# A change to a kernel

A Trainium2 kernel in raw Bass. Each change is traced through the code before it is run; then its result is given, and at the end why.

## The inputs

From the reference program:

~~~python
D_MODEL = 1024
BATCH = 1
SEQ = 1024
DEPTH = 1
GRID_W = 64
CTX_LEN = 256
EPS = 1e-6
ROPE_THETA = 10000.0
Q_BLOCK = 128
BRANCH_WIDTH = D_MODEL // 2
N_BRANCH = 3
DA_HEADS = 4
DA_V_DIM = BRANCH_WIDTH // DA_HEADS
DA_QK_DIM = DA_V_DIM // 2
POOL_WINDOWS = (2, 4, 8, 16)
POOL_GROUPS = 4
POOL_GROUP = BRANCH_WIDTH // POOL_GROUPS
WA_HEAD_DIM = 64
WA_HEADS = BRANCH_WIDTH // WA_HEAD_DIM
WA_KV_HEADS = 2
WA_GROUP = WA_HEADS // WA_KV_HEADS
WA_WINDOW = 128
WA_BLOCK = 128
D_FF = ((8 * D_MODEL + 3 * 256 - 1) // (3 * 256)) * 256
IN_SPLITS = (
    DA_HEADS * 2 * DA_QK_DIM,
    DA_HEADS * 2 * DA_QK_DIM,
    DA_HEADS * DA_V_DIM,
    BRANCH_WIDTH,
    WA_HEADS * WA_HEAD_DIM,
    WA_KV_HEADS * WA_HEAD_DIM,
    WA_KV_HEADS * WA_HEAD_DIM,
    N_BRANCH * D_MODEL,
)
kernel_name = 'hybrid_diffattn_pool_swa_adaln_block'
_drawn_inputs = setup_inputs
def setup_inputs(seed: int = 0) -> dict:
    key = jax.random.key(seed)
    ks = jax.random.split(key, 17)
    def nrm(k, shape, s):
        return jax.random.normal(k, shape, jnp.float32) * s
    return {
        'x': nrm(ks[0], (BATCH, SEQ, D_MODEL), 1.0),
        'c': nrm(ks[1], (BATCH, D_MODEL), 1.0),
        'ctx': nrm(ks[2], (BATCH, CTX_LEN, D_MODEL), 1.0),
        'c_ctx': nrm(ks[3], (D_MODEL,), 1.0),
        'w_ada': nrm(ks[4], (DEPTH, D_MODEL, 6 * D_MODEL), 0.5 * D_MODEL ** -0.5),
        'b_ada': nrm(ks[5], (DEPTH, 6 * D_MODEL), 0.02),
        'norm_g': 1.0 + nrm(ks[6], (DEPTH, 4, D_MODEL), 0.02),
        'w_in': nrm(ks[7], (DEPTH, D_MODEL, IN_WIDTH), D_MODEL ** -0.5),
        'da_lambda': nrm(ks[8], (DEPTH, 4, DA_QK_DIM), 0.1),
        'da_subln_g': 1.0 + nrm(ks[9], (DEPTH, DA_V_DIM), 0.02),
        'pool_w': nrm(ks[10], (DEPTH, POOL_GROUPS, POOL_GROUP, POOL_GROUP), POOL_GROUP ** -0.5),
        'pool_scale': 1.0 + nrm(ks[11], (DEPTH, BRANCH_WIDTH), 0.02),
        'wa_sink': nrm(ks[12], (DEPTH, WA_HEADS), 0.5),
        'w_branch': nrm(ks[13], (DEPTH, N_BRANCH, BRANCH_WIDTH, D_MODEL), BRANCH_WIDTH ** -0.5),
        'w_out': nrm(ks[14], (DEPTH, D_MODEL, D_MODEL), D_MODEL ** -0.5),
        'w_ffn_in': nrm(ks[15], (DEPTH, D_MODEL, 2 * D_FF), D_MODEL ** -0.5),
        'w_ffn_out': nrm(ks[16], (DEPTH, D_FF, D_MODEL), D_FF ** -0.5),
    }
def setup_inputs(seed=0):
    import zlib
    import numpy as np
    out = dict(_drawn_inputs(seed))
    spreads = {}
    factors = {'norm_g': 4.145, 'da_lambda': 5.024, 'da_subln_g': 8.0, 'pool_scale': 8.0, 'wa_sink': 8.0}
    for name, (base, spread) in spreads.items():
        noise = np.random.default_rng([zlib.crc32(name.encode()), seed]).standard_normal(out[name].shape)
        drawn = base * np.exp(spread * noise) if base else spread * noise
        out[name] = jnp.asarray(drawn.astype(out[name].dtype))
    for name, factor in factors.items():
        out[name] = (out[name] * factor).astype(out[name].dtype)
    return out
~~~

## The kernel

This version passes the check below. Parts that the changes do not touch are left out, as marked.

~~~python
import math
from contextlib import ExitStack
import numpy as np
import concourse.bass as bass
from concourse import mybir
F32 = mybir.dt.float32
F32R = mybir.dt.float32r
ALU = mybir.AluOpType
ACT = mybir.ActivationFunctionType
AX = mybir.AxisListType
P = 128
D = 1024
SEQ = 1024
CTX = 256
TOK = SEQ + CTX
KC = D // P
TL = SEQ // P
TT = TOK // P
HALF = 512
NH = SEQ // HALF
GRID_W = 64
# ... lines 22 to 30 left out
BC = BW // P
POOL_WINDOWS = (2, 4, 8, 16)
D_FF = ((8 * D + 3 * 256 - 1) // (3 * 256)) * 256
# ... lines 34 to 37 left out
GW = 3 * P
# ... lines 39 to 44 left out
class Chain:
    def __init__(self, eng, sem, base=0):
        self.eng, self.sem, self.base, self.n = eng, sem, base, 0
    def did(self, ins):
        ins.then_inc(self.sem, 1)
        self.n += 1
    def settle(self):
        self.eng.wait_ge(self.sem, self.base + self.n)
    def link(self, ins):
        self.did(ins)
# ... lines 55 to 68 stand in the diff
        ada_b = sb("ada_b", [P, 48])
        norm_g = sb("norm_g", [P, 4, KC])
        mod = sb("mod", [P, 2 * KC, 2])
        A = sb("A", [P, KC, 2])
        lamv = sb("lamv", [P, 4, HD])
        lamp = sb("lamp", [P, 2, HD])
        lamd = sb("lamd", [P, 4])
# ... lines 76 to 85 stand in the diff
        @block.sync
        def _(sp):
            for dst, src in ((cond, io["cT"]), (ada_b, io["b_adaT"]), (norm_g, io["norm_gT"]), (ident, io["ident"]),
                             (sub_g, io["sub_g"])):
                sp.dma_start(dst[:], src).then_inc(small_in, 16)
            sp.dma_start(lamv[:].rearrange("p a b -> p (a b)"),
                         io["da_lambda"].to_broadcast([P, 4 * HD])).then_inc(small_in, 16)
            xv = io["x"].rearrange("(t p) d -> p t d", p=P)
            cv = io["ctx"].rearrange("(t p) d -> p t d", p=P)
# ... lines 95 to 115 stand in the diff
                    pe.wait_ge(full_ready, u - 3)
                for j, t in enumerate(CH[c]):
                    mm = pe.transpose(banks[u % 4][:, j * P:(j + 1) * P], xt[:, t, k * P:(k + 1) * P], ident[:])
                mm.then_inc(turned, 1)
        @block.scalar
        def _(act):
            act.wait_ge(small_in, 96)
            act.activation(econd[:], cond[:], ACT.Exp, scale=-1.0).then_inc(e_ready, 1)
            act.wait_ge(lam_dots, 1)
            act.activation(lamd[:, 2:4], lamd[:, 0:2], ACT.Exp).then_inc(lam_exp, 1)
            for t in range(TT):
                if t in (0, 4, 8):
                    act.wait_ge(x_in[t // 4], 16)
                if t:
                    act.wait_ge(sq_done, t)
                act.activation(junk[:], xt[:, t, :], ACT.Square, accum_out=ss[:, t:t + 1]).then_inc(sq_done, 1)
                if t == CH[t // 4][-1]:
                    act.wait_ge(mean_ready, t // 4 + 1)
                    act.activation(rs[:, t // 4 * 4:t + 1], ss[:, t // 4 * 4:t + 1], ACT.Sqrt).then_inc(rs_ready, 1)
            act.wait_ge(ab_ready, 2)
# ... lines 136 to 146 stand in the diff
            v.wait_ge(small_in, 96)
            v.wait_ge(e_ready, 1)
            ch.link(v.tensor_scalar(econd[:], econd[:], 1.0, None, ALU.add))
            ch.link(v.reciprocal(econd[:], econd[:]))
            v.tensor_tensor(silu[:].rearrange("p k c -> p c k"), cond[:], econd[:], ALU.mult).then_inc(silu_ready, 1)
            ch.link(v.tensor_tensor(keep["silu_x"][:], cond[:, 0, :], econd[:, 0, :], ALU.mult))
            for i in range(2):
                ins = v.tensor_tensor_reduce(out=lamp[:, i, :], in0=lamv[:, 2 * i, :], in1=lamv[:, 2 * i + 1, :],
                                             scale=1.0, scalar=0.0, op0=ALU.mult, op1=ALU.add,
# ... lines 156 to 158 left out
            ch.did(v.scalar_tensor_tensor(out=neg_lam[:], in0=lamd[:, 3:4], scalar=-LAM_INIT, in1=lamd[:, 2:3],
                                          op0=ALU.add, op1=ALU.subtract))
            ch.link(v.tensor_scalar(sub_g[:], sub_g[:], 1.0 - LAM_INIT, None, ALU.mult))
            for c in range(3):
                a, b = CH[c][0], CH[c][-1] + 1
                v.wait_ge(sq_done, b)
                v.tensor_scalar(ss[:, a:b], ss[:, a:b], 1.0 / D, EPS, ALU.mult, ALU.add).then_inc(mean_ready, 1)
                v.wait_ge(rs_ready, c + 1)
# ... lines 167 to 175 stand in the diff
                                       op0=ALU.add, op1=ALU.mult).then_inc(ab_ready, 1)
# ... lines 177 to 190 stand in the diff
        raw = [sb(f"raw{j}", [P, GW]) for j in range(2)]
        rot = sb("rot", [P, UNITS, HD])
# ... lines 193 to 199 stand in the diff
        st_out, v_out = [sem(f"pj_st_out{j}") for j in range(2)], [sem(f"pj_v_out{j}") for j in range(2)]
        def content(kind, t):
            if kind == "q":
                return 0, 6, False
# ... lines 204 to 207 left out
        LAST = 2
# ... lines 209 to 211 left out
            return (it * 2 + j) * (TT // 2) + t // 2
        CR = 2
        block = ctx.enter_context(nc.Block())
        @block.sync
# ... lines 216 to 223 stand in the diff
                        sp.wait_ge(w_lo_ready, (it * 2 + j + 1) * KC)
                        sp.dma_start(w_raw[j][:], io["w_tok"][it * 2 + j + 2]).then_inc(w_in[j], 16)
                    for t in range(tiles(kind)):
                        col, units, has_v = content(kind, t)
                        skip = 4 - units if kind == "kv" else 0
                        if has_v:
                            sp.wait_ge(raw_ready, item(it, j, t) + 1 + 4)
                            sp.dma_start(io["vals"][it * 2 + j, t], raw[t % 2][:, 2 * P:GW]).then_inc(v_out[t % 2], 16)
# ... lines 232 to 234 left out
            with sp.Fori(0, LAST) as it:
                turn(it, LOOP_KINDS, lambda j: io["stacks_da"][it * 2 + j], True)
            turn(LAST, LAST_KINDS, lambda j: io["stacks_wa"][4 * j:4 * j + 4 + 2 * j], False)
            for s in range(2):
                sp.wait_ge(st_out[s], 16 * (uses(LAST, 1, TL) + 1))
                sp.wait_ge(v_out[s], 16 * (uses(LAST, 1, 0) + 1))
        @block.tensor
        def _(pe):
            def accumulate(it, j, t, kind):
                col, units, has_v = content(kind, t)
# ... lines 245 to 250 stand in the diff
            def turn_units(it, j, t, kind):
                col, units, has_v = content(kind, t)
                pe.wait_ge(cut_ready, item(it, j, t) + 1 + CR)
                pe.wait_ge(st_ready, item(it, j, t) + 1)
                for u in range(units):
                    mm = pe.transpose(banks[4 + 2 * (t % 2) + u // 4][:, (u % 4) * P:(u % 4 + 1) * P],
                                      cut[t % 2][:, u, :, :].rearrange("p a d -> p (a d)").bitcast(F32), ident[:])
                mm.then_inc(turned, 1)
# ... lines 259 to 266 stand in the diff
                        turn_units(it, jj, tt, kk)
                turn_units(it, j, t, kind)
            pe.sem_inc(turned, CR)
            with pe.Fori(0, LAST) as it:
                turn(it, LOOP_KINDS)
            turn(LAST, LAST_KINDS)
        @block.scalar
        def _(act):
            def weight_hi(group, slot, k, landed):
                act.wait_ge(w_in[slot], landed)
                act.activation(w_hi[slot][:, k, :], w_raw[slot][:, k, :], ACT.Copy).then_inc(w_hi_ready, 1)
            def copy_units(it, j, t, kind):
                col, units, has_v = content(kind, t)
                act.wait_ge(turned, item(it, j, t) + 1 + CR)
# ... lines 281 to 288 left out
            def turn(it, kinds, more):
                todo = [(j, t, kind) for j, kind in enumerate(kinds) for t in range(tiles(kind))]
                for i, (j, t, kind) in enumerate(todo):
# ... lines 292 to 295 left out
                    act.activation(raw[t % 2][:, col:GW], banks[(2 * j + t) % 4][:, col:GW], ACT.Copy).then_inc(raw_ready, 1)
# ... lines 297 to 305 left out
                act.sem_inc(st_out[s], 16)
                act.sem_inc(v_out[s], 16)
            for k in range(KC):
                weight_hi(0, 0, k, 16)
# ... lines 310 to 325 stand in the diff
                col, units, has_v = content(kind, t)
                src, c = raw[t % 2], cut[t % 2]
                v.wait_ge(raw_ready, item(it, j, t) + 1 + 4)
                v.wait_ge(turned, item(it, j, t) + 1)
                x = src[:, col:col + units * HD].rearrange("p (u d) -> p u d", d=HD)
                if t < TL:
# ... lines 332 to 334 left out
                    ch.did(v.tensor_tensor(rot[:, 0:units, :], x, cs, ALU.mult))
                    ch.did(v.tensor_tensor(swp[:, 0:units, 0:HD:2], x[:, :, 1:HD:2], sn[:, :, 0:HD:2], ALU.mult))
                    ch.link(v.tensor_tensor(swp[:, 0:units, 1:HD:2], x[:, :, 0:HD:2], sn[:, :, 1:HD:2], ALU.mult))
                    x = rot[:, 0:units, :]
                    ch.link(v.tensor_tensor(x, x, swp[:, 0:units, :], ALU.add))
                ch.did(v.tensor_copy(c[:, 0:units, 0, :], x))
                ch.settle()
                v.tensor_tensor(c[:, 0:units, 1, :], x, c[:, 0:units, 0, :].bitcast(F32), ALU.subtract)\
# ... lines 343 to 348 stand in the diff
                for j, kind in enumerate(kinds):
                    for t in range(tiles(kind)):
                        cut_tile(ch, it, j, t, kind)
                return ch.n
            with v.Fori(0, LAST) as it:
                assert turn(it, LOOP_KINDS) == OWN
            turn(LAST, LAST_KINDS)
# ... lines 356 to 361 left out
        mm = pe.matmul(out, sl, mh, start=False, stop=last)
    return mm
def features(nc, sem, banks, io, keep):
    h_hi, h_lo, psum = keep["h_hi"], keep["h_lo"], keep["psum"]
# ... lines 366 to 371 left out
    PIECES = 4 * D // AC
    A_TURNS = PIECES // 4
    with ExitStack() as ctx:
        sb = lambda n, s, d=F32: ctx.enter_context(nc.sbuf_tensor(n, s, d))
        w_raw = [sb(f"f_raw{j}", [P, KC, P]) for j in range(2)]
        w_hi = [sb(f"f_hi{j}", [P, KC, P], F32R) for j in range(2)]
        w_lo = [sb(f"f_lo{j}", [P, KC, P], F32R) for j in range(2)]
        gst = [sb(f"gst{j}", [P, HALF]) for j in range(2)]
# ... lines 380 to 393 left out
        w_in, piece_in = [sem(f"ft_w_in{j}") for j in range(2)], [sem(f"ft_piece_in{j}") for j in range(2)]
        w_hi_ready, w_lo_ready, acc_done, taken = sem("ft_w_hi"), sem("ft_w_lo"), sem("ft_acc"), sem("ft_taken")
# ... lines 396 to 401 left out
        block = ctx.enter_context(nc.Block())
        @block.sync
        def _(sp):
            for j in range(2):
                sp.dma_start(w_raw[j][:], io["w_feat"][j]).then_inc(w_in[j], 16)
            for dst, src in ((pw, io["pool_w"]), (pscale, io["pool_scaleT"]), (badaT, io["b_adaT"]), (ngT, io["norm_gT"])):
                sp.dma_start(dst[:], src).then_inc(small_in, 16)
            def load_w(f, slot):
                sp.wait_ge(w_lo_ready, f - 1)
                sp.dma_start(w_raw[slot][:], io["w_feat"][f]).then_inc(w_in[slot], 16)
            def load_piece(q, slot):
                sp.wait_ge(piece_used, q + 1)
                sp.dma_start(piece[slot][:], io["w_ada"].rearrange("(k p) n -> p k n", p=P)
                             .rearrange("p k (a n) -> a p k n", n=AC)[2 * D // AC + q]).then_inc(piece_in[slot], 16)
            def store_gate(f):
                for n in range(NH):
                    sp.wait_ge(gst_ready, (f - G) * NH + n + 1)
                    sp.dma_start(gates[f - G][:, n * HALF:(n + 1) * HALF], gst[n][:]).then_inc(gst_out[n], 16)
# ... lines 420 to 445 left out
            for i in range(2):
                if i:
                    sp.wait_ge(row_used, 1)
                sp.dma_start(brow[:], io["b_ada"][0:1, (2 + 3 * i) * D:(3 + 3 * i) * D].to_broadcast([P, D])).then_inc(row_in, 16)
                sp.dma_start(grow[:], io["norm_g"][1 + 2 * i:2 + 2 * i, :].to_broadcast([P, D])).then_inc(row_in, 16)
# ... lines 451 to 456 left out
        def _(pe):
            def tile(f, slot):
                pe.wait_ge(w_lo_ready, f + 1)
# ... lines 460 to 496 left out
        def _(act):
            def weight_hi(f, slot, landed):
                act.wait_ge(w_in[slot], landed)
                act.wait_ge(acc_done, f + 1)
                act.activation(w_hi[slot][:], w_raw[slot][:], ACT.Copy).then_inc(w_hi_ready, 1)
# ... lines 502 to 536 left out
        def _(pool):
            with pool.Fori(0, TILES // 2) as it:
                for j in range(2):
                    pool.wait_ge(w_hi_ready, it * 2 + j + 1)
                    nc.gpsimd.tensor_tensor(w_lo[j][:], w_raw[j][:], w_hi[j][:].bitcast(F32),
                                            ALU.subtract).then_inc(w_lo_ready, 1)
        @block.vector
        def _(v):
# ... lines 545 to 551 left out
            v.tensor_tensor(pw_lo[:], pw[:], pw_hi[:].bitcast(F32), ALU.subtract).then_inc(pw_ready, 1)
            for g, w in enumerate(POOL_WINDOWS):
# ... lines 554 to 569 left out
                v.tensor_tensor(pl_lo[:], other[:, 0:SEQ], pl_hi[:].bitcast(F32), ALU.subtract).then_inc(pooled, 1)
# ... lines 571 to 575 left out
            with v.Fori(0, A_TURNS) as it:
                own = Chain(v, dve, it * (4 * (KC - 1)) + n0)
                for q in range(4):
# ... lines 579 to 581 left out
                    for k in range(1, KC):
                        ins = v.scalar_tensor_tensor(out=out, in0=piece[q % 2][:, k, :], scalar=silu_x[:, k:k + 1], in1=out,
# ... lines 584 to 600 left out
def diff(nc, sem, banks, io, keep):
    psum, ident, neg_lam, o, ss = keep["psum"], keep["ident"], keep["neg_lam"], keep["o"], keep["o_ss"]
# ... lines 603 to 605 left out
    with ExitStack() as ctx:
        sb = lambda n, s, d=F32: ctx.enter_context(nc.sbuf_tensor(n, s, d))
# ... lines 608 to 623 left out
        turned, free = ([sem(f"da_{n}{b}") for b in range(2)] for n in ("turned", "free"))
# ... lines 625 to 628 left out
        def slot(it, i, what):
            n = 3 * (i - LAG_TURN) + RING.index(what)
            return n % 2, it * USES + n // 2
        block = ctx.enter_context(nc.Block())
        @block.sync
        def _(sp):
            def load_head(h):
                j = h % 2
                src = io["stacks_da"][h]
                for dst, s in ((q_st[j][:], src[0:2, :, 0:SEQ]), (k_st[j][:], src[2:4])):
                    sp.dma_start(dst.bitcast(F32), s.rearrange("s p n -> p s n")).then_inc(head_in[j], 16)
                for a0, b0 in ((0, HD), (HD, 0)):
                    sp.dma_start(k_sw[j][a0:a0 + HD].bitcast(F32),
                                 src[2:4, b0:b0 + HD].rearrange("s p n -> p s n")).then_inc(head_in[j], 16)
                sp.dma_start(val[j][:], io["vals"][h].rearrange("t p n -> p t n")).then_inc(head_in[j], 16)
            load_head(0)
            load_head(1)
            for j in range(2):
                sp.wait_ge(av_done, TL * (j + 1))
                load_head(2 + j)
# ... lines 649 to 784 left out
def window(nc, sem, banks, io, keep):
    psum, ident, y_hi, y_lo = keep["psum"], keep["ident"], keep["y_hi"], keep["y_lo"]
    o_da, ss, sub_g = keep["o"], keep["o_ss"], keep["sub_g"]
    UN = 2 * TL
# ... lines 789 to 791 left out
    with ExitStack() as ctx:
        sb = lambda n, s, d=F32: ctx.enter_context(nc.sbuf_tensor(n, s, d))
# ... lines 794 to 811 left out
        turned, free = ([sem(f"wa_{n}{b}") for b in range(4)] for n in ("turned", "free"))
# ... lines 813 to 830 left out
        def slot(kv, what, u, part=0):
            n = ring[what, u, part]
            return n % 4, kv * PER_BANK + n // 4
        block = ctx.enter_context(nc.Block())
# ... lines 835 to 932 left out
        def _(act):
# ... lines 934 to 963 left out
            for g in range(GROUPS):
                act.wait_ge(da_turned, g + 1)
                act.activation(y_hi[0][:, g // NH, g % NH * HALF:(g % NH + 1) * HALF], banks[g % 4], ACT.Copy,
                               scale=sub_g[:, 0:1]).then_inc(ya_hi_ready, 1)
# ... lines 968 to 982 left out
        def _(pool):
            for n in range(BC):
                pool.wait_ge(yb_hi_ready, n + 1)
                nc.gpsimd.tensor_tensor(y_lo[1][:, n, :], y_in[n % 2][:], y_hi[1][:, n, :].bitcast(F32),
                                        ALU.subtract).then_inc(yb_lo_ready, 1)
# ... lines 988 to 1074 left out
def merge(nc, sem, banks, io, keep):
    y_hi, y_lo, m = keep["y_hi"], keep["y_lo"], keep["m"]
    psum = keep["psum"]
    WN = 3 * BC * P
    with ExitStack() as ctx:
        sb = lambda n, s, d=F32: ctx.enter_context(nc.sbuf_tensor(n, s, d))
        w_raw = [sb(f"b_raw{j}", [P, 3, BC, P]) for j in range(2)]
        w_hi = [sb(f"b_hi{j}", [P, 3, BC, P], F32R) for j in range(2)]
        w_lo = [sb(f"b_lo{j}", [P, 3, BC, P], F32R) for j in range(2)]
        g = [sb(f"b_g{j}", [P, 3, SEQ]) for j in range(2)]
        tmp = sb("b_tmp", [P, SEQ])
        w_in, g_in = [sem(f"mg_w_in{j}") for j in range(2)], [sem(f"mg_g_in{j}") for j in range(2)]
        w_hi_ready, w_lo_ready, acc_done, m_ready, taken, dve = (sem(f"mg_{n}") for n in
# ... lines 1088 to 1090 left out
        block = ctx.enter_context(nc.Block())
        @block.sync
        def _(sp):
            def load(i, j):
                sp.dma_start(w_raw[j][:], io["w_br"][i]).then_inc(w_in[j], 16)
                sp.dma_start(g[j][:], gates[i]).then_inc(g_in[j], 16)
            load(0, 0)
            load(1, 1)
            with sp.Fori(0, TURNS - 1) as it:
                for j in range(2):
                    sp.wait_ge(w_lo_ready, it * 2 + j + 1)
                    sp.wait_ge(m_ready, it * 2 + j + 1)
                    load(it * 2 + j + 2, j)
        @block.tensor
        def _(pe):
            def tile(t, j, phase):
                pe.wait_ge(w_lo_ready, t + 1)
                for i in range(3):
                    r = (3 * phase + i) % 4
                    pe.wait_ge(taken, t * 3 + i + 1)
                    for k in range(BC):
                        mm = wide_product(pe, [banks[2 * r + n] for n in range(NH)],
                                          (w_hi[j][:, i, k, :], w_lo[j][:, i, k, :]),
                                          [(y_hi[i][:, k, n * HALF:(n + 1) * HALF], y_lo[i][:, k, n * HALF:(n + 1) * HALF])
                                           for n in range(NH)], k == 0, k == BC - 1)
                    mm.then_inc(acc_done, 1)
            with pe.Fori(0, TURNS // 2) as it:
                for q in range(4):
                    tile(it * 4 + q, q % 2, q)
        @block.scalar
        def _(act):
            with act.Fori(0, TURNS) as it:
                for j in range(2):
                    act.wait_ge(w_in[j], it * 16 + 16)
                    act.wait_ge(acc_done, (it * 2 + j) * 3 + 1)
                    act.activation(w_hi[j][:], w_raw[j][:], ACT.Copy).then_inc(w_hi_ready, 1)
        @block.gpsimd
        def _(pool):
            with pool.Fori(0, TURNS) as it:
                for j in range(2):
                    pool.wait_ge(w_hi_ready, it * 2 + j + 1)
                    nc.gpsimd.tensor_tensor(w_lo[j][:], w_raw[j][:], w_hi[j][:].bitcast(F32),
                                            ALU.subtract).then_inc(w_lo_ready, 1)
        @block.vector
        def _(v):
# ... lines 1136 to 1138 left out
            with v.Fori(0, TURNS // 2) as it:
                ch = Chain(v, dve, it * OWN)
                for q in range(4):
# ... lines 1142 to 1144 left out
                    for i in range(3):
                        r = (3 * q + i) % 4
                        v.wait_ge(acc_done, t * 3 + i + 8)
                        ins = v.tensor_tensor(out if i == 0 else tmp[:], psum[:, 2 * r * HALF:2 * (r + 1) * HALF],
# ... lines 1149 to 1157 left out
def residual(nc, sem, banks, io, keep):
    psum, ident, m, h_hi, h_lo = keep["psum"], keep["ident"], keep["m"], keep["h2_hi"], keep["h2_lo"]
    A2, B2, row = keep["A2"], keep["B2"], keep["gate_row"][0]
    with ExitStack() as ctx:
        sb = lambda n, s, d=F32: ctx.enter_context(nc.sbuf_tensor(n, s, d))
        w_raw = [sb(f"o_raw{j}", [P, D]) for j in range(2)]
        w_hi, w_lo = sb("o_hi", [P, KC, D], F32R), sb("o_lo", [P, KC, D], F32R)
# ... lines 1165 to 1167 left out
        full = sb("o_full", [P, KC, P])
        ss, rs = sb("o_ss", [P, 2, 2]), sb("o_rs", [P, 2, 2])
        w_in, x_in, x_out = ([sem(f"rs_{n}{j}") for j in range(2)] for n in ("w_in", "x_in", "x_out"))
        w_hi_ready, w_lo_ready, m_hi_ready, m_lo_ready = (sem(f"rs_{n}") for n in ("w_hi", "w_lo", "m_hi", "m_lo"))
        acc_done, ss_ready, mean_ready, root_ready, taken = (sem(f"rs_{n}") for n in ("acc", "ss", "mean", "root", "taken"))
        x_ready, xn_ready, turned, full_ready, h_ready, dve = (sem(f"rs_{n}") for n in ("x", "xn", "turned", "full", "h", "dve"))
        block = ctx.enter_context(nc.Block())
        @block.sync
        def _(sp):
            for k in range(KC):
                if k >= 2:
                    sp.wait_ge(w_lo_ready, k - 1)
                sp.dma_start(w_raw[k % 2][:], io["w_out"][k * P:(k + 1) * P, :]).then_inc(w_in[k % 2], 16)
            for t in range(TL):
                if t >= 2:
                    sp.wait_ge(x_out[t % 2], 16 * (t // 2))
                    sp.wait_ge(xn_ready, t - 1)
                sp.dma_start(x[t % 2][:], io["x"][t * P:(t + 1) * P, :]).then_inc(x_in[t % 2], 16)
                if t:
                    sp.wait_ge(x_ready, t)
                    sp.dma_start(io["x_mid"][t - 1], x[(t - 1) % 2][:]).then_inc(x_out[(t - 1) % 2], 16)
            sp.wait_ge(x_ready, TL)
            sp.dma_start(io["x_mid"][TL - 1], x[(TL - 1) % 2][:]).then_inc(x_out[(TL - 1) % 2], 16)
            for j in range(2):
                sp.wait_ge(x_out[j], 16 * TL // 2)
# ... lines 1193 to 1250 left out
        def _(pool):
            def cut_m(t):
                pool.wait_ge(m_hi_ready, t + 1)
                nc.gpsimd.tensor_tensor(m_lo[t % 2][:], m[:, :, t * P:(t + 1) * P], m_hi[t % 2][:].bitcast(F32),
                                        ALU.subtract).then_inc(m_lo_ready, 1)
            for t in range(TL):
                cut_m(t)
        @block.vector
        def _(v):
# ... lines 1260 to 1263 left out
            for t in range(TL):
# ... lines 1265 to 1285 left out
                v.tensor_tensor(h_lo[at], full[:], h_hi[at].bitcast(F32), ALU.subtract).then_inc(h_ready, 1)
def ffn_in(nc, sem, banks, io, keep):
    psum, h_hi, h_lo, f = keep["psum"], keep["h2_hi"], keep["h2_lo"], keep["f"]
    DEPTH = 4
    TURNS = 2 * FC // DEPTH
    with ExitStack() as ctx:
        sb = lambda n, s, d=F32: ctx.enter_context(nc.sbuf_tensor(n, s, d))
        w_raw = [sb(f"i_raw{j}", [P, KC, P]) for j in range(2)]
        w_hi = [sb(f"i_hi{j}", [P, KC, P], F32R) for j in range(2)]
        w_lo = [sb(f"i_lo{j}", [P, KC, P], F32R) for j in range(2)]
        act_g = [sb(f"i_act{j}", [P, HALF]) for j in range(2)]
        w_in = [sem(f"fi_w_in{j}") for j in range(2)]
        w_hi_ready, w_lo_ready, acc_done, silu_ready, f_ready = (sem(f"fi_{n}") for n in ("w_hi", "w_lo", "acc", "silu", "f"))
        w_ff = io["w_ff"]
        block = ctx.enter_context(nc.Block())
        @block.sync
        def _(sp):
            for j in range(2):
                sp.dma_start(w_raw[j][:], w_ff[0, j]).then_inc(w_in[j], 16)
            with sp.Fori(1, FC) as m:
                for j in range(2):
                    sp.wait_ge(w_lo_ready, m * 2 + j - 1)
                    sp.dma_start(w_raw[j][:], w_ff[m, j]).then_inc(w_in[j], 16)
        @block.tensor
        def _(pe):
            with pe.Fori(0, TURNS) as it:
                for b in range(DEPTH):
                    pe.wait_ge(w_lo_ready, it * DEPTH + b + 1)
                    if b % 2 == 0:
                        pe.wait_ge(f_ready, it * DEPTH + b + 1)
                    for k in range(KC):
                        mm = wide_product(pe, [banks[2 * b + n] for n in range(NH)],
                                          (w_hi[b % 2][:, k, :], w_lo[b % 2][:, k, :]),
                                          [(h_hi[:, k, n * HALF:(n + 1) * HALF], h_lo[:, k, n * HALF:(n + 1) * HALF])
                                           for n in range(NH)], k == 0, k == KC - 1)
                    mm.then_inc(acc_done, 1)
        @block.scalar
        def _(act):
            def weight_hi(b, slot, landed):
                act.wait_ge(w_in[slot], landed)
                act.wait_ge(acc_done, b + 1)
                act.activation(w_hi[slot][:], w_raw[slot][:], ACT.Copy).then_inc(w_hi_ready, 1)
            def silu(it, b):
                act.wait_ge(acc_done, it * DEPTH + b + 3)
                for n in range(NH):
                    act.wait_ge(f_ready, it * DEPTH + b + n + 3)
                    act.activation(act_g[n][:], banks[2 * b + n], ACT.Silu).then_inc(silu_ready, 1)
            def turn(it, more):
                for b in range(DEPTH):
                    if b % 2 == 0:
                        silu(it, b)
                    if b < 2 or more:
                        weight_hi(it * DEPTH + b + 2, b % 2, (it * 2 + b // 2 + 1) * 16 + 16)
            weight_hi(0, 0, 16)
            weight_hi(1, 1, 16)
            with act.Fori(0, TURNS - 1) as it:
                turn(it, True)
            turn(TURNS - 1, False)
        @block.gpsimd
        def _(pool):
            with pool.Fori(0, FC) as m:
                for j in range(2):
                    pool.wait_ge(w_hi_ready, m * 2 + j + 1)
                    nc.gpsimd.tensor_tensor(w_lo[j][:], w_raw[j][:], w_hi[j][:].bitcast(F32),
                                            ALU.subtract).then_inc(w_lo_ready, 1)
        @block.vector
        def _(v):
            v.sem_inc(f_ready, 4)
            v.sem_inc(acc_done, 2)
            with v.Fori(0, TURNS) as it:
                for b in range(1, DEPTH, 2):
                    v.wait_ge(acc_done, it * DEPTH + b + 3)
                    for n in range(NH):
                        v.wait_ge(silu_ready, it * DEPTH + b + n)
                        v.tensor_tensor(f[:, it * 2 + b // 2, n * HALF:(n + 1) * HALF], banks[2 * b + n], act_g[n][:],
                                        ALU.mult).then_inc(f_ready, 1)
def ffn_out(nc, sem, banks, io, keep):
    psum, f, row = keep["psum"], keep["f"], keep["gate_row"][1]
    T = 4
    with ExitStack() as ctx:
        sb = lambda n, s, d=F32: ctx.enter_context(nc.sbuf_tensor(n, s, d))
        w_raw = [sb(f"u_raw{j}", [P, D]) for j in range(2)]
        w_hi, w_lo = ([sb(f"u_{n}{j}", [P, D], F32R) for j in range(2)] for n in ("hi", "lo"))
# ... lines 1369 to 1373 left out
        w_in, x_in = [sem(f"fo_w_in{j}") for j in range(2)], sem("fo_x_in")
        w_hi_ready, w_lo_ready, f_hi_ready, f_lo_ready, acc_k, acc_done = (
            sem(f"fo_{n}") for n in ("w_hi", "w_lo", "f_hi", "f_lo", "acc_k", "acc"))
# ... lines 1377 to 1379 left out
        block = ctx.enter_context(nc.Block())
        @block.sync
        def _(sp):
            w_out = io["w_ffn_out"].rearrange("(k p) n -> k p n", p=P)
            def load_x(c):
                for t in range(T):
                    sp.dma_start(x[t][:], io["x_mid"][c * T + t]).then_inc(x_in, 16)
            load_x(0)
            for j in range(2):
                sp.dma_start(w_raw[j][:], w_out[j]).then_inc(w_in[j], 16)
            for c in range(NH):
                with sp.Fori(0, FC // 2 - 1) as it:
                    for j in range(2):
                        sp.wait_ge(w_lo_ready, it * 2 + (j + c * FC + 1))
                        sp.dma_start(w_raw[j][:], w_out[it * 2 + j + 2]).then_inc(w_in[j], 16)
                if c + 1 < NH:
                    for j in range(2):
                        sp.wait_ge(w_lo_ready, c * FC + FC - 1 + j)
                        sp.dma_start(w_raw[j][:], w_out[j]).then_inc(w_in[j], 16)
# ... lines 1399 to 1405 left out
        def _(pe):
            def chunk(step, j, first, last):
                pe.wait_ge(w_lo_ready, step + 1)
# ... lines 1409 to 1430 left out
        def _(act):
            def cut(step, c, k, j, landed):
                act.wait_ge(w_in[j], landed)
# ... lines 1434 to 1436 left out
                act.activation(w_hi[j][:], w_raw[j][:], ACT.Copy).then_inc(w_hi_ready, 1)
                act.activation(f_hi[j][:], f[:, k, c * HALF:(c + 1) * HALF], ACT.Copy).then_inc(f_hi_ready, 1)
            def copy_out(c):
                for t in range(T):
# ... lines 1441 to 1443 left out
                    act.activation(y[t][:], psum[:, 2 * t * HALF:2 * (t + 1) * HALF], ACT.Copy).then_inc(y_copied, 1)
# ... lines 1445 to 1467 left out
        def _(pool):
            for c in range(NH):
                with pool.Fori(0, FC // 2) as it:
                    for j in range(2):
                        pool.wait_ge(f_hi_ready, it * 2 + (c * FC + j + 1))
                        nc.gpsimd.tensor_tensor(f_lo[j][:], f[:, it * 2 + j, c * HALF:(c + 1) * HALF], f_hi[j][:].bitcast(F32),
                                                ALU.subtract).then_inc(f_lo_ready, 1)
        @block.vector
        def _(v):
            def weight_lo(step, j):
                v.wait_ge(w_hi_ready, step + 1)
                v.tensor_tensor(w_lo[j][:], w_raw[j][:], w_hi[j][:].bitcast(F32), ALU.subtract).then_inc(w_lo_ready, 1)
            ch = Chain(v, dve)
            for k in range(2):
                weight_lo(k, k)
            for c in range(NH):
                with v.Fori(1, FC // 2) as it:
                    for j in range(2):
                        weight_lo(it * 2 + (c * FC + j), j)
                if c + 1 < NH:
                    for k in range(2):
                        weight_lo((c + 1) * FC + k, k)
                v.wait_ge(ss_ready, T * (c + 1))
                v.tensor_scalar(ss[:], ss[:], 1.0 / D, EPS, ALU.mult, ALU.add).then_inc(mean_ready, 1)
                v.wait_ge(root_ready, c + 1)
                ch.link(v.reciprocal(ss[:], ss[:]))
                v.wait_ge(x_in, 16 * T * (c + 1))
                for t in range(T):
                    ch.link(v.scalar_tensor_tensor(out=y[t][:], in0=y[t][:], scalar=ss[:, t:t + 1], in1=row[:], op0=ALU.mult,
                                                   op1=ALU.mult))
                    v.tensor_tensor(y[t][:], y[t][:], x[t][:], ALU.add).then_inc(out_ready, 1)
def tables():
    f = np.float32
    rows = SEQ // GRID_W
    row = np.repeat(np.arange(rows, dtype=f), GRID_W)
# ... lines 1503 to 1518 left out
def lay_out(x, c, ctx, c_ctx, w_ada, b_ada, norm_g, w_in, da_lambda, da_subln_g, pool_w, pool_scale, wa_sink,
            w_branch, w_out, w_ffn_in, w_ffn_out):
    a = lambda v: np.ascontiguousarray(v)
    w = np.asarray(w_in)[0]
# ... lines 1523 to 1525 left out
    groups += [[(qw0 + 6 * HD, P), (kw0, P), (vw0, P)], [(qw0, GW)]]
    chunks = lambda m: m.reshape(m.shape[0] // P, P, -1).transpose(1, 0, 2)
    w_tok = a(np.stack([chunks(np.concatenate([w[:, s:s + n] for s, n in g], axis=1)) for g in groups]))
# ... lines 1529 to 1533 left out
    return {
# ... lines 1535 to 1537 left out
        "w_tok": w_tok, "w_feat": w_feat, "da_lambda": a(np.asarray(da_lambda)[0].reshape(1, -1)),
# ... lines 1539 to 1542 left out
SCRATCH = {"stacks_da": [DA_HEADS, 4, P, TOK], "stacks_wa": [10, P, TOK], "vals": [DA_HEADS + 1, TT, P, P],
           "gates": [3, KC, P, SEQ], "yb": [BC, P, SEQ], "x_mid": [TL, P, D]}
def program(nc, io, upto=99):
    with ExitStack() as ctx:
        taken = []
        def sem(name):
            taken.append(nc.alloc_semaphore(name=name))
            return taken[-1]
        tensor = lambda stack, n, s, d=F32, side="left": stack.enter_context(nc.sbuf_tensor(n, s, d, side=side))
        psum = ctx.enter_context(nc.psum_tensor("psum", [P, 8 * HALF], F32))
        banks = [psum[:, i * HALF:(i + 1) * HALF] for i in range(8)]
        keep = {"psum": psum, "silu_x": tensor(ctx, "silu_x", [P, KC]), "ident": tensor(ctx, "ident", [P, P]),
                "neg_lam": tensor(ctx, "neg_lam", [P, 1]), "sub_g": tensor(ctx, "sub_g_sb", [P, 1]),
                "gate_row": [tensor(ctx, f"gate_row{i}", [P, D]) for i in range(2)],
                "A2": tensor(ctx, "A2", [P, KC]), "B2": tensor(ctx, "B2", [P, KC])}
# ... lines 1558 to 1566 stand in the diff
            return
        o_stack = ctx.enter_context(ExitStack())
        keep["o"] = tensor(o_stack, "o", [P, DA_HEADS * TL, P], F32, "right")
        keep["o_ss"] = tensor(o_stack, "o_squares", [P, DA_HEADS * TL], F32, "right")
        diff(nc, sem, banks, io, keep)
        if upto < 5:
# ... lines 1573 to 1575 left out
        with ExitStack() as ys, ExitStack() as ms:
# ... lines 1577 to 1580 left out
            keep["m"] = tensor(ms, "m", [P, KC, SEQ], F32, "right")
            if upto >= 6:
                merge(nc, sem, banks, io, keep)
            ys.close()
            with ExitStack() as h2:
                keep["h2_hi"] = tensor(h2, "h2_hi", [P, KC, SEQ], F32R)
                keep["h2_lo"] = tensor(h2, "h2_lo", [P, KC, SEQ], F32R)
                if upto >= 7:
                    residual(nc, sem, banks, io, keep)
                ms.close()
                keep["f"] = tensor(ctx, "f", [P, FC, SEQ], F32, "right")
                if upto >= 8:
                    ffn_in(nc, sem, banks, io, keep)
        if upto >= 9:
# ... lines 1595 to 1601 left out
    io = {k: nc.dram_tensor(f"in_{k}", a.shape, mybir.dt.from_np(a.dtype), kind="ExternalInput").ap()
          for k, a in laid.items()}
    for k, shape in SCRATCH.items():
        io[k] = nc.dram_tensor(f"{k}_dram", shape, F32, kind="Internal").ap()
# ... lines 1606 to 1609 left out
~~~

## The check

Each version is built for the chip and then run in the instruction-level simulator with its race detector on. The run must end, and the outputs must be finite and agree with the reference within bounds. A version can fail by a data race, a semaphore race, a deadlock, NaN or inf, wrong values, a read of memory that it has not written, or a refusal by the build. The simulator fills memory that was never written with NaN and refuses most reads of bytes that still belong to an earlier tile.

## Change 1, to the kernel above

~~~diff
--- before.py
+++ after.py
@@ -55,14 +55,18 @@
         self.settle()
 def prepare(nc, sem, banks, io, keep):
     h_hi, h_lo, ident, neg_lam, sub_g = keep["h_hi"], keep["h_lo"], keep["ident"], keep["neg_lam"], keep["sub_g"]
-    ADA = 4
+    AW = 256
+    ADA, BUFS = 2 * D // AW, 4
     UN = [(c, k) for c in range(3) for k in range(KC)]
     with ExitStack() as ctx:
         sb = lambda n, s, d=F32: ctx.enter_context(nc.sbuf_tensor(n, s, d))
         xt = sb("xt", [P, TT, D])
-        ada = [sb(f"ada{j}", [P, KC, HALF]) for j in range(ADA)]
+        ada = [sb(f"ada{j}", [P, KC, AW]) for j in range(BUFS)]
         junk = sb("junk", [P, D])
-        full = sb("full", [P, 2, HALF])
+        full = sb("full", [P, 4, HALF])
+        row = sb("ada_row", [2, 2 * D])
+        ROW_BANKS = 2 * D // HALF
+        rows = keep["psum"][0:2, 4 * HALF:8 * HALF]
         cond = sb("cond", [P, 2, KC])
         econd = sb("econd", [P, 2, KC])
         silu = sb("silu", [P, KC, 2])
@@ -76,10 +80,12 @@
         ss = sb("ss", [P, TT])
         rs = sb("rs", [P, TT])
         small_in, x_in = sem("pr_small_in"), [sem(f"pr_x_in{j}") for j in range(3)]
-        ada_in = [sem(f"pr_ada_in{j}") for j in range(ADA)]
-        e_ready, silu_ready, ada_done, ab_ready = sem("pr_e"), sem("pr_silu"), sem("pr_ada_done"), sem("pr_ab")
+        ada_in = [sem(f"pr_ada_in{j}") for j in range(BUFS)]
+        e_ready, silu_ready, ada_used, ab_ready = sem("pr_e"), sem("pr_silu"), sem("pr_ada_used"), sem("pr_ab")
+        row_ready, ada_turned = sem("pr_row"), sem("pr_ada_turned")
         sq_done, mean_ready, rs_ready, xn_ready = sem("pr_sq"), sem("pr_mean"), sem("pr_rs"), sem("pr_xn")
-        turned, full_ready, h_ready, dve, act_own = sem("pr_turned"), sem("pr_full"), sem("pr_h"), sem("pr_dve"), sem("pr_act")
+        turned, full_ready, hi_ready, dve = sem("pr_turned"), sem("pr_full"), sem("pr_hi"), sem("pr_dve")
+        lo_ready = [sem(f"pr_lo{j}") for j in range(2)]
         lam_dots, lam_exp = sem("pr_lam_dots"), sem("pr_lam_exp")
         CH = [range(0, 4), range(4, 8), range(8, 10)]
         block = ctx.enter_context(nc.Block())
@@ -95,21 +101,27 @@
             av = io["w_ada"].rearrange("(k p) n -> p k n", p=P)
             sp.dma_start(xt[:, 0:4, :], xv[:, 0:4, :]).then_inc(x_in[0], 16)
             for j in range(ADA):
-                sp.dma_start(ada[j][:], av[:, :, j * HALF:(j + 1) * HALF]).then_inc(ada_in[j], 16)
-                if j == 1:
+                if j >= BUFS:
+                    sp.wait_ge(ada_used, j - BUFS + 1)
+                sp.dma_start(ada[j % BUFS][:], av[:, :, j * AW:(j + 1) * AW]).then_inc(ada_in[j % BUFS], 16)
+                if j == ADA - 3:
                     sp.dma_start(xt[:, 4:8, :], xv[:, 4:8, :]).then_inc(x_in[1], 16)
-                    sp.dma_start(xt[:, 8:10, :], cv).then_inc(x_in[2], 16)
+            sp.dma_start(xt[:, 8:10, :], cv).then_inc(x_in[2], 16)
+            for j in range(2):
+                sp.dma_start(keep["w_raw"][j][:], io["w_tok"][j]).then_inc(keep["w_in"][j], 16)
         @block.tensor
         def _(pe):
             pe.wait_ge(silu_ready, 1)
             for j in range(ADA):
-                pe.wait_ge(ada_in[j], 16)
-                for b in range(4):
-                    n = 4 * j + b
-                    for k in range(KC):
-                        mm = pe.matmul(banks[7][:, 2 * n:2 * n + 2], ada[j][:, k, b * P:(b + 1) * P], silu[:, k, :],
-                                       start=(k == 0), stop=(k == KC - 1))
-            mm.then_inc(ada_done, 1)
+                pe.wait_ge(ada_in[j % BUFS], 16 * (j // BUFS + 1))
+                for k in range(KC):
+                    mm = pe.matmul(rows[:, j * AW:(j + 1) * AW], silu[:, k, :], ada[j % BUFS][:, k, :], start=(k == 0),
+                                   stop=(k == KC - 1))
+                mm.then_inc(ada_used, 1)
+            pe.wait_ge(row_ready, ROW_BANKS)
+            for n in range(2 * KC):
+                mm = pe.transpose(banks[4][:, 2 * n:2 * n + 2], row[:, n * P:(n + 1) * P], ident[0:2, 0:2])
+            mm.then_inc(ada_turned, 1)
             for u, (c, k) in enumerate(UN):
                 pe.wait_ge(xn_ready, [4, 8, 10][c])
                 if u >= 4:
@@ -136,11 +148,21 @@
             for u, (c, k) in enumerate(UN):
                 w = len(CH[c]) * P
                 act.wait_ge(turned, u + 1)
-                if u >= 2:
-                    act.wait_ge(h_ready, u - 1)
+                if u >= 4:
+                    act.wait_ge(lo_ready[u % 2], u // 2 - 1)
                 i = 1 if c == 2 else 0
-                act.activation(full[:, u % 2, 0:w], banks[u % 4][:, 0:w], ACT.Identity, scale=A[:, k, i:i + 1],
+                act.activation(full[:, u % 4, 0:w], banks[u % 4][:, 0:w], ACT.Identity, scale=A[:, k, i:i + 1],
                                bias=mod[:, k, i:i + 1]).then_inc(full_ready, 1)
+        def low_part(eng, u, c, k):
+            w, t0 = len(CH[c]) * P, CH[c][0] * P
+            eng.wait_ge(hi_ready, u + 1)
+            eng.tensor_tensor(h_lo[:, k, t0:t0 + w], full[:, u % 4, 0:w], h_hi[:, k, t0:t0 + w].bitcast(F32),
+                              ALU.subtract).then_inc(lo_ready[u % 2], 1)
+        @block.gpsimd
+        def _(pool):
+            for u, (c, k) in enumerate(UN):
+                if u % 2:
+                    low_part(pool, u, c, k)
         @block.vector
         def _(v):
             ch = Chain(v, dve)
@@ -167,9 +189,12 @@
                 ch.link(v.reciprocal(rs[:, a:b], rs[:, a:b]))
                 for t in CH[c]:
                     v.tensor_scalar(xt[:, t, :], xt[:, t, :], rs[:, t:t + 1], None, ALU.mult).then_inc(xn_ready, 1)
-            v.wait_ge(ada_done, 1)
+            for j in range(ROW_BANKS):
+                v.wait_ge(ada_used, (j + 1) * HALF // AW)
+                v.tensor_copy(row[:, j * HALF:(j + 1) * HALF], banks[4 + j][0:2, :]).then_inc(row_ready, 1)
+            v.wait_ge(ada_turned, 1)
             for i in range(2):
-                ch.did(v.tensor_tensor(mod[:, :, i], banks[7][:, i:4 * KC:2], ada_b[:, 0:2 * KC], ALU.add))
+                ch.did(v.tensor_tensor(mod[:, :, i], banks[4][:, i:4 * KC:2], ada_b[:, 0:2 * KC], ALU.add))
             ch.settle()
             for i in range(2):
                 v.scalar_tensor_tensor(out=A[:, :, i], in0=mod[:, KC:2 * KC, i], scalar=1.0, in1=norm_g[:, 0, :],
@@ -177,14 +202,14 @@
             for u, (c, k) in enumerate(UN):
                 w, t0 = len(CH[c]) * P, CH[c][0] * P
                 v.wait_ge(full_ready, u + 1)
-                ch.link(v.tensor_copy(h_hi[:, k, t0:t0 + w], full[:, u % 2, 0:w]))
-                v.tensor_tensor(h_lo[:, k, t0:t0 + w], full[:, u % 2, 0:w], h_hi[:, k, t0:t0 + w].bitcast(F32),
-                                ALU.subtract).then_inc(h_ready, 1)
+                v.tensor_copy(h_hi[:, k, t0:t0 + w], full[:, u % 4, 0:w]).then_inc(hi_ready, 1)
+                if u % 2 == 0:
+                    low_part(v, u, c, k)
 def project(nc, sem, banks, io, keep):
     h_hi, h_lo, ident = keep["h_hi"], keep["h_lo"], keep["ident"]
     with ExitStack() as ctx:
         sb = lambda n, s, d=F32: ctx.enter_context(nc.sbuf_tensor(n, s, d))
-        w_raw = [sb(f"w_raw{j}", [P, KC, GW]) for j in range(2)]
+        w_raw, w_in = keep["w_raw"], keep["w_in"]
         w_hi = [sb(f"w_hi{j}", [P, KC, GW], F32R) for j in range(2)]
         w_lo = [sb(f"w_lo{j}", [P, KC, GW], F32R) for j in range(2)]
         cosT, sinT = sb("cosT", [P, TL, HD]), sb("sinT", [P, TL, HD])
@@ -193,7 +218,7 @@
         swp = sb("swp", [P, UNITS, HD])
         cut = [sb(f"cut{j}", [P, UNITS, 2, HD], F32R) for j in range(2)]
         st = [sb(f"st{j}", [P, UNITS, P], F32R) for j in range(2)]
-        table_in, w_in = sem("pj_table_in"), [sem(f"pj_w_in{j}") for j in range(2)]
+        table_in = sem("pj_table_in")
         w_hi_ready, w_lo_ready = sem("pj_w_hi"), sem("pj_w_lo")
         acc_done, raw_ready, cut_ready = sem("pj_acc"), sem("pj_raw"), sem("pj_cut")
         turned, st_ready, dve = sem("pj_turned"), sem("pj_st"), sem("pj_dve")
@@ -216,8 +241,6 @@
         def _(sp):
             sp.dma_start(cosT[:], io["cosT"]).then_inc(table_in, 16)
             sp.dma_start(sinT[:], io["sinT"]).then_inc(table_in, 16)
-            for j in range(2):
-                sp.dma_start(w_raw[j][:], io["w_tok"][j]).then_inc(w_in[j], 16)
             def turn(it, kinds, stacks, more):
                 for j, kind in enumerate(kinds):
                     if more:
@@ -245,6 +268,8 @@
                 bank = banks[(2 * j + t) % 4]
                 pe.wait_ge(raw_ready, item(it, j, t) + 1)
                 for k in range(KC):
+                    if t == 0:
+                        pe.wait_ge(w_lo_ready, it * 2 * KC + (j * KC + k + 1))
                     mm = parts_product(pe, bank[:, col:GW], (h_hi[:, k, t * P:(t + 1) * P], h_lo[:, k, t * P:(t + 1) * P]),
                                        (w_hi[j][:, k, col:GW], w_lo[j][:, k, col:GW]), k == 0, k == KC - 1)
                 mm.then_inc(acc_done, 1)
@@ -259,8 +284,6 @@
             def turn(it, kinds):
                 todo = [(j, t, kind) for j, kind in enumerate(kinds) for t in range(tiles(kind))]
                 for i, (j, t, kind) in enumerate(todo):
-                    if t == 0:
-                        pe.wait_ge(w_lo_ready, (it * 2 + j + 1) * KC)
                     accumulate(it, j, t, kind)
                     if i:
                         jj, tt, kk = todo[i - 1]
@@ -310,16 +333,18 @@
             with act.Fori(0, LAST) as it:
                 turn(it, LOOP_KINDS, True)
             turn(LAST, LAST_KINDS, False)
+        def weight_lo(eng, group, slot):
+            for k in range(KC):
+                eng.wait_ge(w_hi_ready, group * KC + k + 1)
+                eng.tensor_tensor(w_lo[slot][:, k, :], w_raw[slot][:, k, :], w_hi[slot][:, k, :].bitcast(F32),
+                                  ALU.subtract).then_inc(w_lo_ready, 1)
         @block.gpsimd
         def _(pool):
-            def weight_lo(group, slot):
-                for k in range(KC):
-                    pool.wait_ge(w_hi_ready, group * KC + k + 1)
-                    nc.gpsimd.tensor_tensor(w_lo[slot][:, k, :], w_raw[slot][:, k, :], w_hi[slot][:, k, :].bitcast(F32),
-                                            ALU.subtract).then_inc(w_lo_ready, 1)
-            with pool.Fori(0, LAST + 1) as it:
+            pool.wait_ge(w_lo_ready, KC)
+            weight_lo(pool, 1, 1)
+            with pool.Fori(1, LAST + 1) as it:
                 for j in range(2):
-                    weight_lo(it * 2 + j, j)
+                    weight_lo(pool, it * 2 + j, j)
         @block.vector
         def _(v):
             def cut_tile(ch, it, j, t, kind):
@@ -343,6 +368,7 @@
                  .then_inc(cut_ready, 1)
             OWN = 2 * (5 * TL + (TT - TL))
             v.sem_inc(cut_ready, CR)
+            weight_lo(v, 0, 0)
             v.wait_ge(table_in, 32)
             def turn(it, kinds):
                 ch = Chain(v, dve, it * OWN)
@@ -1558,9 +1584,12 @@
         with ExitStack() as first:
             keep["h_hi"] = tensor(first, "h_hi", [P, KC, TOK], F32R)
             keep["h_lo"] = tensor(first, "h_lo", [P, KC, TOK], F32R)
-            prepare(nc, sem, banks, io, keep)
-            if upto >= 2:
-                project(nc, sem, banks, io, keep)
+            with ExitStack() as pj:
+                keep["w_raw"] = [tensor(pj, f"w_raw{j}", [P, KC, GW], F32, "right") for j in range(2)]
+                keep["w_in"] = [sem(f"pj_w_in{j}") for j in range(2)]
+                prepare(nc, sem, banks, io, keep)
+                if upto >= 2:
+                    project(nc, sem, banks, io, keep)
             if upto >= 3:
                 features(nc, sem, banks, io, keep)
         if upto < 4:
~~~

### Trace

1. The hunks in order.
 - `prepare` sizes: AW=256, ADA=2048/256=8, BUFS=4. `ada` slots halve, `full` gets 4 slots, `row` [2, 2048] is new, and `rows` is banks 4..7 on partitions 0:2.
 - Semaphores: `ada_used`, `row_ready`, `ada_turned`, `hi_ready` and `lo_ready[2]` come in. `ada_done`, `h_ready` and `act_own` go.
 - SP: recycled `ada` loads, moved x/ctx loads, and prefetch of `w_tok` groups 0 and 1.
 - PE: silu is now stationary, then 16 transposes go into bank 4.
 - ACT: `full[u % 4]` with `lo_ready` waits. Pool and Vector share the low parts.
 - Vector: copies banks 4..7 to `row`, and `mod` reads bank 4.
 - `project`: `w_raw` and `w_in` come from `keep`, the SP loads go, PE waits per k, and group 0's low part moves to Vector.
 - `program`: `w_raw` is placed on the right side around `prepare` and `project`.

2. Recycling of `ada`. SP at j=4 waits `ada_used` ≥ 1, then refills slot 0; j=7 waits ≥ 4 and refills slot 3. The increment rides on the k=7 matmul of tile j-4, and the Trainium skill (TensorE) says matmuls complete in program order, so all eight reads are over. PE waits `16 * (j // BUFS + 1)`: 16 for j=0..3, 32 for j=4..7. The second DMA on a slot's semaphore is issued only after PE passed the first 16, so two DMAs never share one in flight. Closed.

3. Does SP starve someone? x chunk 1 goes out at j=5, after `ada_used` ≥ 2. PE needs only `silu_ready` and `ada_in` there. Vector makes silu from `small_in` 96 and `e_ready`, before any x chunk, and ACT signals `e_ready` before any `x_in` wait. ctx follows j=7, which needs `ada_used` 4. Nothing in that chain waits on `x_in[1]` or `x_in[2]`. Vector then takes the three chunks, copies rows, and PE is held at `row_ready` 4 until then; ACT's squares and roots need from PE only `ada_used` 2 and 4, through SP's loads. No cycle.

4. The matmul. Stationary `silu[:, k, :]` is [128,2], moving `ada` is [128,256], and out is [2,256] on partitions 0:2. j=0 writes bank 4 columns 0..255, j=1 columns 256..511, and j=7 the upper half of bank 7. Each output stays in one bank. Does j=1's `start` destroy j=0? It clears the bits of bank 4, quadrant 0, but not data, and j=0's group has already had its k=7 add. Closed.

5. The row copies. Vector waits `(j + 1) * HALF // AW` = 2, 4, 6, 8, so bank 4+j is complete in both halves. PE may then be writing bank 5 or later while Vector reads bank 4: different banks. Copy j fills `row[:, 512j:512j+512]`, and the four cover all 2048 columns. The reads are F32 in PSUM and the writes are SBUF on two partitions, both legal.

6. The transposes. PE waits `row_ready` 4, so Vector has left bank 4 before PE writes it. Input [2,128], identity `ident[0:2, 0:2]`, out [128,2] at columns 2n..2n+1, n=0..15, 32 columns. `ident` is among the six `small_in` loads (96), which Vector waited for before `silu_ready`, and PE waited on that. Each transpose's start clears bits only; nothing accumulates. Value: column 2n+i on partition p is row i, element 128n+p, the same placement as the old `banks[7]` product. `mod[:, :, i]` reads `i:4 * KC:2`, 16 elements, after `ada_turned` 1. PE's next writes go to banks 0..3, away from Vector's read of bank 4. Closed.

7. The `full` ring. ACT at u=4 writes slot 0 after `lo_ready[0]` ≥ 1, which is unit 0's low part; u=5 waits `lo_ready[1]` ≥ 1, unit 1; u=12 waits `lo_ready[0]` ≥ 5, unit 8, fifth of the evens; u=23 waits `lo_ready[1]` ≥ 10, unit 19, tenth of the odds. Could the high copy still read the slot? `low_part` waits `hi_ready` u+1, so the copy finished first. Each `lo_ready` has one engine incrementing it, evens Vector and odds Pool, and `hi_ready` only Vector. Vector's even low part reads its own `h_hi` behind that wait, as the Trainium skill (VectorE) requires for a same-engine read-after-write. PE's bank reuse still waits `full_ready` u-3: at u=4, one, meaning bank 0 has been read.

8. Pool operands: `full`, `h_hi`, `h_lo` are all SBUF, no PSUM. Units write disjoint `h_lo` columns. Unit 23's Pool write is read by PE in `project` with no named semaphore; the two are in separate `nc.Block()`s. The same boundary ordered Vector's last `h_lo` write before, but the Pool leg is new. The block's closing code is not printed, so this is a residual risk.

9. Prefetch. `keep["w_raw"]` is alive from before `prepare` until after `project`, so no tensor overlaps the landing DMA. ACT waits `w_in[slot]` 16 before reading. SP's refill of slot 0 waits `w_lo_ready` ≥ 8, which implies both readers of group 0 finished and the first DMA had landed. Closed.

10. `w_lo_ready` now has two producers. Vector adds 1..8, each after `w_hi_ready` k+1. Pool first waits `w_lo_ready` ≥ KC, then adds 9..16 (group 1) and, in `Fori(1, 3)`, groups 2..5 up to 48. Increments of the two engines are thus ordered, and no threshold can be met by a mixture. PE's `it * 2 * KC + (j * KC + k + 1)` gives 1..8 at it=0 j=0, 9..16 for j=1, and 41..48 at it=2 j=1; the last equals the old bulk threshold. Later tiles of a kind sit behind t=0 on PE.

11. Can Vector's group 0 part hang `project`? It needs `w_hi_ready` 1..8, which ACT issues straight from `for k in range(KC): weight_hi(0, 0, k, 16)` before its first turn. `sem_inc(cut_ready, CR)` precedes it. The chain semaphore `dve` is not touched, so `OWN` holds. Group 1's ACT placement is left out, but Pool's demand there is unchanged. The `w_lo` output in F32R on Vector is a form `ffn_out` already uses.

12. Space in `prepare`, per partition. Large: h_hi+h_lo 81920, xt 40960, ada 4·8·256·4=32768, junk 4096, full 8192, row 8192, w_raw 2·8·384·4=24576; sum 200704. Outer: gate_row 8192, ident 512, silu_x 32, A2+B2 64, two scalars padded to 64; sum 8864. Small, padded to 32: cond, econd, silu 192, ada_b 192, norm_g 128, mod 128, A 64, lamv 1024, lamp 512, lamd 32, ss+rs 128; sum 2400. Total 211968, against about 212,800: about 800 bytes spare. The version before was 207872. It fits, though the Trainium skill gives the limit as about 208 KiB, and the padding is an assumption. `project` is smaller: 81920+73728+8864 plus about 22.5 KB.

13. Names: `act_own` and `ada_done` have no user left in the printed `prepare`, and `h_ready` is replaced everywhere there. Semaphores grow by three in `prepare`.

14. Weighing. The riskiest new access is PE's transpose into bank 4 over rows Vector reads, closed by `pe.wait_ge(row_ready, ROW_BANKS)`. The shared `w_lo_ready` is closed by `pool.wait_ge(w_lo_ready, KC)`. What remains is the space margin of about 800 bytes and the Pool leg of the block boundary, neither shown to fail. The forecast is a pass.

Verdict before the run: it passes the check (chance of passing: 82 in 100).

### Result

The version passed the check.

## Why change 1 passed

A near version failed with a data race:

~~~text
PsumBankConflict: PSUM bank conflict (core 0): DVE READ(psum) and the earlier PE WRITE(psum) both use PSUM bank 6, partitions 0-31, and nothing orders them: the earlier instruction is PE instruction #48 and engine DVE is only synchronized with PE instructions through #40.
Prior Instruction I-131 :  PE Matmult out=[dt.float32@psum_set+3328:[[4096, 2], [1, 256]]] in=[dt.float32@ada1_set+1792:[[2048, 128], [1, 256]], dt.float32@silu_set+14:[[16, 128], [1, 2]]] start_tensor_calc=False stop_tensor_calc=True tile_size=(128, 32) tile_position=(0, 0)  update:S[pr_ada_used]++1
[cut]
~~~

From that version to this one:

~~~diff
--- before.py
+++ after.py
@@ -66,4 +66,5 @@
         full = sb("full", [P, 4, HALF])
         row = sb("ada_row", [2, 2 * D])
+        ROW_BANKS = 2 * D // HALF
         rows = keep["psum"][0:2, 4 * HALF:8 * HALF]
         cond = sb("cond", [P, 2, KC])
@@ -118,5 +119,5 @@
                                    stop=(k == KC - 1))
                 mm.then_inc(ada_used, 1)
-            pe.wait_ge(row_ready, ADA)
+            pe.wait_ge(row_ready, ROW_BANKS)
             for n in range(2 * KC):
                 mm = pe.transpose(banks[4][:, 2 * n:2 * n + 2], row[:, n * P:(n + 1) * P], ident[0:2, 0:2])
@@ -189,7 +190,7 @@
                 for t in CH[c]:
                     v.tensor_scalar(xt[:, t, :], xt[:, t, :], rs[:, t:t + 1], None, ALU.mult).then_inc(xn_ready, 1)
-            for j in range(ADA):
-                v.wait_ge(ada_used, j + 1)
-                v.tensor_copy(row[:, j * AW:(j + 1) * AW], rows[:, j * AW:(j + 1) * AW]).then_inc(row_ready, 1)
+            for j in range(ROW_BANKS):
+                v.wait_ge(ada_used, (j + 1) * HALF // AW)
+                v.tensor_copy(row[:, j * HALF:(j + 1) * HALF], banks[4 + j][0:2, :]).then_inc(row_ready, 1)
             v.wait_ge(ada_turned, 1)
             for i in range(2):
~~~

Each PSUM bank that Vector copies must have no product left to be written into it. One 256-column product fills half a bank: j=0 and j=1 share bank 4, and j=6 and j=7 share bank 7. The passing loop waits `v.wait_ge(ada_used, (j + 1) * HALF // AW)`, that is 2, 4, 6 and 8, and only then reads `banks[4 + j][0:2, :]`. Both halves are finished, and any product still running is in a later bank.

The near version waited `j + 1` and copied 256 columns. At j=4 it waited for 5 products, 40 matmuls, and read the lower half of bank 6. PE could still be writing the upper half. The message names that write: PE #48 is the k=7 matmul of product 5, its output offset 3328 equals 2048 + 5·256, and Vector was synchronized only through #40. The columns are disjoint, but the bank and partitions 0-31 are the same. That this counts as a conflict is stated by the message, and the Trainium skill's PSUM page gives the same rule: guard by bank and quadrant, not by address.

`pe.wait_ge(row_ready, ROW_BANKS)` then waits for all four copies before the transposes overwrite bank 4. The near version's wait for 8 copies did that too.

On a chip. No chip run of this version is shown, and a pass in the simulator leaves that open.

The trace in hindsight. The forecast was right. Step 5 decided it: the waits 2, 4, 6, 8 leave each bank "complete in both halves", and this is exactly what the near version lacked. Recounted: the space total 211968, the `lo_ready` thresholds 1, 1, 5, 10, and `w_lo_ready` up to 48. Step 14 ranked the transpose into bank 4 as riskiest, but the near break lay in the row copies of step 5. Step 12 rested on assumed padding, and step 8 on an unprinted block end. The pass settles that the build found space and that the simulator saw no race over Pool's last `h_lo` write. Step 11 left the placement of group 1's high part unseen; the pass shows no hang there.

To carry over. When a matmul output is narrowed so that several products share one PSUM bank and quadrant, check that another engine's read waits for the last product there, or that PE waits for that read before it writes the remaining ones; waiting just for the columns it reads is not enough.
